# A change to a kernel

A Trainium2 kernel in Tile for eight cores. Each change is traced through the code before it is run; then its result is given, and at the end why.

## The inputs

From the reference program:

~~~python
D_MODEL = 1024
BATCH = 1
SEQ = 1024
DEPTH = 1
DEC_BATCH = 1
DEC_SEQ = 1024
PAST_LEN = 128
HEAD_DIM = 64
HEADS_PER_GROUP = 4
ATTN_PATTERNS = ((128, 1), (512, 4), (2048, 16))
N_ATTN_HEADS = HEADS_PER_GROUP * len(ATTN_PATTERNS)
ATTN_WIDTH = N_ATTN_HEADS * HEAD_DIM
ATTN_OUT_WIDTH = HEADS_PER_GROUP * HEAD_DIM
ROPE_DIM = HEAD_DIM // 4
ROPE_THETA = 500000.0
POOL_WINDOWS = (2, 4, 8, 16)
POOL_WIDTH = D_MODEL // 2
POOL_GROUP = POOL_WIDTH // len(POOL_WINDOWS)
IN_WIDTH = POOL_WIDTH + 3 * ATTN_WIDTH
D_FF = -(-8 * D_MODEL // (3 * 256)) * 256
BLOCK_Q = 64
NORM_EPS = 1e-6
kernel_name = "gated_pool_dilated_attn_encoder"
_drawn_inputs = setup_float32
def setup_float32(seed: int = 0) -> dict:
    key = jax.random.key(0)
    ks = jax.random.split(key, 18)
    f32 = jnp.float32
    def dense(k, shape, fan_in):
        return jax.random.normal(k, shape, f32) * (fan_in ** -0.5)
    def gain(k, shape):
        return 1.0 + 0.05 * jax.random.normal(k, shape, f32)
    return {
        "x_prompt": jax.random.normal(ks[0], (BATCH, SEQ, D_MODEL), f32),
        "x_sample": jax.random.normal(ks[1], (DEC_BATCH, DEC_SEQ, D_MODEL), f32),
        "norm_mix": gain(ks[2], (DEPTH, D_MODEL)),
        "w_in": dense(ks[3], (DEPTH, D_MODEL, IN_WIDTH), D_MODEL),
        "pool_maps": dense(ks[4], (DEPTH, len(POOL_WINDOWS), POOL_GROUP, POOL_GROUP), POOL_GROUP),
        "pool_scale": gain(ks[5], (DEPTH, POOL_WIDTH)),
        "w_up_pool": dense(ks[6], (DEPTH, POOL_WIDTH, D_MODEL), POOL_WIDTH),
        "w_up_attn": dense(ks[7], (DEPTH, ATTN_OUT_WIDTH, D_MODEL), ATTN_OUT_WIDTH),
        "w_gate": dense(ks[8], (DEPTH, D_MODEL, 2 * D_MODEL), D_MODEL),
        "b_gate": 0.02 * jax.random.normal(ks[9], (DEPTH, 2 * D_MODEL), f32),
        "w_out": dense(ks[10], (DEPTH, D_MODEL, D_MODEL), D_MODEL),
        "norm_ffn": gain(ks[11], (DEPTH, D_MODEL)),
        "w_ffn_gate": dense(ks[12], (DEPTH, D_MODEL, D_FF), D_MODEL),
        "w_ffn_up": dense(ks[13], (DEPTH, D_MODEL, D_FF), D_MODEL),
        "w_ffn_down": dense(ks[14], (DEPTH, D_FF, D_MODEL), D_FF),
        "norm_final": gain(ks[15], (D_MODEL,)),
    }
def setup_float32(seed=0):
    import zlib
    import numpy as np
    out = dict(_drawn_inputs(seed))
    spreads = {}
    factors = {'b_gate': 8.0}
    for name, (base, spread) in spreads.items():
        noise = np.random.default_rng([zlib.crc32(name.encode()), seed]).standard_normal(out[name].shape)
        drawn = base * np.exp(spread * noise) if base else spread * noise
        out[name] = __import__('jax').numpy.asarray(drawn.astype(out[name].dtype))
    for name, factor in factors.items():
        out[name] = (out[name] * factor).astype(out[name].dtype)
    return out
def setup_inputs():
    return {k: jnp.asarray(v).astype(jnp.bfloat16) for k, v in setup_float32(0).items()}
~~~

## The kernel

This version passes the check below.

~~~python
import numpy as np
import ml_dtypes
import concourse.bass as bass
from concourse import mybir
from concourse.kernels.custom_comms.mesh import tile_mesh_alltoall_device
from concourse.libnrt import PhysicalAddress, get_dma_mask_from_physical, logical_to_physical_core_id
BF = mybir.dt.bfloat16
F32 = mybir.dt.float32
ACT = mybir.ActivationFunctionType
ALU = mybir.AluOpType
GROUPS = [list(range(8))]
EPS = 1e-6
NEG = -1e30
def input_shard_spec():
    return {}
def _tables():
    half = 8
    inv = (500000.0 ** (-np.arange(half, dtype=np.float32) / half)).astype(np.float32)
    ang = np.arange(1024, dtype=np.float32)[:, None] * inv[None, :]
    cos, sin = np.cos(ang).T, np.sin(ang).T
    c = np.ones((128, 1024), np.float32)
    s = np.zeros((128, 1024), np.float32)
    rot = np.zeros((128, 128), np.float32)
    for b in (0, 64):
        c[b : b + 8] = cos
        c[b + 8 : b + 16] = cos
        s[b : b + 8] = sin
        s[b + 8 : b + 16] = sin
        for e in range(8):
            rot[b + e + 8, b + e] = -1.0
            rot[b + e, b + e + 8] = 1.0
    q = np.arange(128)[:, None]
    k = np.arange(256)[None, :]
    mid = np.where((k >= q) & (k <= q + 128), 0.0, NEG)
    first = np.where(np.abs(k - q) <= 64, 0.0, NEG)
    last = np.where(np.abs(k - 128 - q) <= 64, 0.0, NEG)
    k2 = np.arange(128)[None, :]
    m2 = np.where((q % 2) == (k2 % 2), 0.0, NEG)
    ident = np.eye(128)
    pos = np.arange(1024)
    icnt = np.zeros((4, 1024), np.float32)
    for i, w in enumerate((2, 4, 8, 16)):
        lo = np.clip(pos - w // 2, 0, 1024)
        hi = np.clip(pos + w // 2, 0, 1024)
        icnt[i] = 1.0 / (hi - lo).astype(np.float32)
    bf = ml_dtypes.bfloat16
    return (
        ident.astype(bf),
        np.concatenate([rot, mid, first, last, m2], axis=1).astype(bf),
        np.concatenate([c, s], axis=1)[[*range(16), *range(64, 80)]].astype(bf),
        icnt,
    )
def kernel(tc, ins, outs):
    nc = tc.nc
    E = mybir.EngineType
    pid = nc.partition_id(engines=[E.SP, E.DVE])
    with tc.manual_schedule(engines={E.PE, E.SP, E.Activation, E.DVE, E.Pool}):
        _body(tc, nc, pid, ins, outs)
def _body(tc, nc, pid, ins, outs):
    hh = pid & 3
    seq = pid >> 2
    idn_np, pack_np, cs_np, icnt_np = _tables()
    idn_d = nc.inline_tensor(idn_np)
    pack_d = nc.inline_tensor(pack_np)
    cs_d = nc.inline_tensor(cs_np)
    icnt_d = nc.inline_tensor(icnt_np)
    w_in = ins["w_in"][0]
    xs_d = (ins["x_prompt"][0], ins["x_sample"][0])
    with (
        tc.sbuf_pool(name="const", bufs=1) as cp,
        tc.sbuf_pool(name="act", bufs=1) as ap,
        tc.sbuf_pool(name="work", bufs=2) as wp,
        tc.sbuf_pool(name="wring", bufs=1) as rp,
        tc.tile_pool(name="dram", bufs=1, space=bass.MemoryType.DRAM) as dp,
        tc.psum_pool(name="ps", bufs=1) as pp,
    ):
        def bank(tag, dt=F32, shape=(128, 512)):
            return pp.tile(list(shape), dt, name="ps" + tag, tag=tag, bufs=2)
        def wtile(nm):
            return rp.tile([128, 4096], BF, name=nm, tag="wring", bufs=7)
        e_ctx = tc.sbuf_pool(name="early", bufs=1)
        ep = e_ctx.__enter__()
        warm = cp.tile([128, 1], F32, name="warm")
        nc.vector.memset(warm[:], 0.0)
        wz = cp.tile([128, 256], BF, name="wz")
        nc.vector.memset(wz[:], 0.0)
        x_seq = [ep.tile([128, 2, 1024], BF, name=f"x_seq{i}", tag=f"X{i}") for i in range(4)]
        vrow = [cp.tile([n, 128], BF, name=f"vrow{n}") for n in (128, 24)]
        nc.vector.memset(vrow[0][:], 0.0)
        idn = cp.tile([128, 128], BF, name="idn")
        nc.scalar.dma_start(idn[:], idn_d[:, :])
        nc.scalar.dma_start(vrow[0][0:8, :], ins["norm_mix"][0].rearrange("(m p) -> m p", p=128))
        ident = idn[:, 0:128]
        nc.scalar.activation(warm[:], warm[:], ACT.Exp)
        def load_x(*tiles):
            def go(x):
                for i in tiles:
                    nc.sync.dma_start(x_seq[i // 2][:, i % 2, :], x[128 * i : 128 * i + 128, :])
            with tc.If(seq < 1) as arm:
                go(xs_d[0])
            with arm.Else():
                go(xs_d[1])
        load_x(0, 1)
        wqkv = ep.tile([128, 8, 9, 64], BF, name="wqkv", tag="W")
        wq_src = w_in[:, 512:2816].rearrange(
            "(kt p) (t g hd e) -> p kt t g (hd e)", p=128, t=3, g=3, hd=4
        )
        col = hh * 64
        def wq_load(eng, sl, t, g):
            eng.dma_start(wqkv[:, :, sl, :], wq_src[:, :, t, g, bass.ds(col, 64)])
        for g in range(2):
            wq_load(nc.sync, 6 + g, 2, g)
        nc.gpsimd.dma_start(vrow[1][0:8, :], ins["norm_ffn"][0].rearrange("(m p) -> m p", p=128))
        nc.gpsimd.dma_start(vrow[1][8:24, :], ins["b_gate"][0].rearrange("(m p) -> m p", p=128))
        load_x(2)
        wq_load(nc.sync, 8, 2, 2)
        load_x(*range(3, 8))
        wq_load(nc.sync, 2, 0, 2)
        wq_load(nc.sync, 3, 1, 2)
        pack = cp.tile([128, 1024], BF, name="pack")
        nc.sync.dma_start(pack[:], pack_d[:, :])
        rotm = pack[:, 0:128]
        m_mid, m_first, m_last = (pack[:, 128 + 256 * i : 384 + 256 * i] for i in range(3))
        m2 = pack[:, 896:1024]
        cs = ep.tile([128, 2048], BF, name="cs")
        nc.gpsimd.memset(cs[:, 0:1024], 1.0)
        nc.gpsimd.memset(cs[:, 1024:2048], 0.0)
        for k in range(2):
            nc.sync.dma_start(cs[64 * k : 64 * k + 16, :], cs_d[16 * k : 16 * k + 16, :])
        wq_load(nc.sync, 0, 0, 0)
        wq_load(nc.sync, 1, 0, 1)
        wq_load(nc.sync, 4, 1, 0)
        wq_load(nc.sync, 5, 1, 1)
        xo = ap.tile([128, 2, 1024], BF, name="xo")
        for a in range(2):
            nc.sync.dma_start(xo[:, a, :], xs_d[a][bass.ds(pid * 128, 128), :])
        wpool = ep.tile([128, 8, 128], BF, name="wpool")
        nc.sync.dma_start(
            wpool[:],
            w_in.rearrange("(kt p) c -> p kt c", p=128)[:, :, bass.ds(hh * 128, 128)],
        )
        icnt = ep.tile([128, 1024], F32, name="icnt")
        nc.sync.dma_start(icnt[:], icnt_d[bass.ds(hh, 1), :].partition_broadcast(128))
        pmap = ep.tile([128, 128], BF, name="pmap")
        nc.sync.dma_start(
            pmap[:],
            ins["pool_maps"][0].rearrange("g c d -> (g c) d")[bass.ds(hh * 128, 128), :],
        )
        pscale = cp.tile([128, 1], BF, name="pscale")
        nc.sync.dma_start(
            pscale[:], ins["pool_scale"].rearrange("o (c u) -> (o c) u", u=1)[bass.ds(hh * 128, 128), :]
        )
        wg_src = ins["w_gate"][0].rearrange("(kt p) c -> p kt c", p=128)
        wg, wo = [], []
        def load_wg(i):
            t = wtile("wg")
            nc.sync.dma_start(
                t[:].rearrange("p (kt c) -> p kt c", kt=8), wg_src[:, :, 512 * i : 512 * i + 512]
            )
            wg.append(t)
        wo_src = ins["w_out"][0].rearrange("(kt p) c -> p kt c", p=128)
        def load_wo(i):
            t = wtile("wo")
            nc.sync.dma_start(
                t[:].rearrange("p (kt c) -> p kt c", kt=8), wo_src[:, :, 512 * i : 512 * i + 512]
            )
            wo.append(t)
        wua = ap.tile([128, 2, 1024], BF, name="wua")
        gfin = cp.tile([128, 1024], BF, name="gfin")
        load_wg(0)
        load_wg(1)
        neghalf = cp.tile([128, 1], F32, name="neghalf")
        nc.gpsimd.memset(neghalf[:], -0.5)
        def rstd(ss_ap, out=None):
            v = wp.tile([128, 1], F32, name="rv", tag="rv", bufs=4)
            r = wp.tile([128, 1], F32, name="rr", tag="rr", bufs=4)[:] if out is None else out
            nc.gpsimd.tensor_scalar(v[:], ss_ap, 1.0 / 1024, EPS, op0=ALU.mult, op1=ALU.add)
            nc.gpsimd.tensor_tensor(r, v[:], neghalf[:], op=ALU.pow)
            return r
        def sumsq(x_ap, dst):
            junk = wp.tile([128, 1024], BF, name="junk", tag="junk", bufs=1)
            nc.scalar.activation(junk[:, 0 : x_ap.shape[1]], x_ap, ACT.Square, accum_out=dst)
        def scaled(x_ap, r):
            d = wp.tile([128, 1024], BF, name="xn", tag="xn", bufs=1)
            nc.vector.tensor_scalar(d[:], x_ap, r, None, op0=ALU.mult)
            return d
        def scaled_T(d, gx, dst, mid=None, tags="AA"):
            for q in range(2):
                if q and mid:
                    mid()
                ps = bank(tags[q], BF, (128, 4, 128))
                for kt in range(4):
                    c0 = 128 * (4 * q + kt)
                    nc.tensor.transpose(ps[:, kt, :], d[:, c0 : c0 + 128], ident)
                nc.vector.tensor_tensor(
                    dst[:, 4 * q : 4 * q + 4, :], ps[:], gx[:, 4 * q : 4 * q + 4, :], op=ALU.mult
                )
        hT = ep.tile([128, 8, 1024], BF, name="hT")
        hO = ap.tile([128, 8, 256], BF, name="hO")
        vtok = ep.tile([128, 8, 3, 64], BF, name="vtok")
        vd = dp.tile([1024, 3, 64], BF, name="vd")
        ss_all = cp.tile([128, 12], F32, name="ss_all")
        gfT = cp.tile([128, 8], BF, name="gfT")
        bgh_t = cp.tile([128, 16], F32, name="bgh")
        bgh = bgh_t[:]
        q01 = ep.tile([128, 1024], BF, name="q01")
        k0, k1, k2 = (ep.tile([128, 1024], BF, name=f"k{g}") for g in range(3))
        q2 = ep.tile([128, 1024], BF, name="q2")
        rn = cp.tile([128, 8], F32, name="rn")
        rb = cp.tile([128, 8], BF, name="rb")
        rrow = ep.tile([128, 1024], BF, name="rrow")
        def norm_start(i, eng=nc.scalar):
            ss = ss_all[:, i : i + 1]
            if i >= 8:
                sumsq(xo[:, i - 8, :], ss)
                return xo[:, i - 8, :], rstd(ss)
            src = x_seq[i // 2][:, i % 2, :]
            if eng is nc.scalar:
                sumsq(src, ss)
            else:
                junk = wp.tile([128, 1024], BF, name="junk0", tag="xn", bufs=1)
                nc.vector.tensor_tensor_reduce(
                    junk[:], src, src, scale=1.0, scalar=0.0, op0=ALU.mult, op1=ALU.add, accum_out=ss
                )
            rstd(ss, rn[:, i : i + 1])
        def x_T(i):
            scaled_T(x_seq[i // 2][:, i % 2, :], gmx, hT[:, :, i * 128 : i * 128 + 128], None, "AC")
        def rstd_row(hf):
            ps = bank("MB"[hf])
            for j in range(4):
                nc.tensor.matmul(
                    ps[:, 128 * j : 128 * j + 128], lhsT=rb[:, 4 * hf + j : 4 * hf + j + 1].to_broadcast([128, 128]),
                    rhs=ident, start=True, stop=True,
                )
            nc.scalar.copy(rrow[:, 512 * hf : 512 * hf + 512], ps[:])
        def rstd_bf(hf):
            nc.gpsimd.tensor_copy(rb[:, 4 * hf : 4 * hf + 4], rn[:, 4 * hf : 4 * hf + 4])
        def scale_tables(hf):
            sl = slice(512 * hf, 512 * hf + 512)
            for c0 in (0, 1024):
                t = cs[:, c0 + 512 * hf : c0 + 512 * hf + 512]
                nc.vector.tensor_tensor(t, t, rrow[:, sl], op=ALU.mult)
        def v_mm(pv, i, c0, c1):
            for kt in range(8):
                nc.tensor.matmul(
                    pv[:, c0:c1], lhsT=hT[:, kt, i * 128 : i * 128 + 128],
                    rhs=wqkv[:, kt, 6:9, :].rearrange("p g e -> p (g e)")[:, c0:c1],
                    start=kt == 0, stop=kt == 7,
                )
        def v_out(pv, i):
            nc.scalar.activation(
                vtok[:, i], pv[:, 0:192].rearrange("p (g e) -> p g e", g=3), ACT.Copy, scale=rn[:, i : i + 1]
            )
        def vproj(i, tag="B"):
            pv = bank(tag)
            v_mm(pv, i, 0, 192)
            v_out(pv, i)
        rope_pending = []
        def qk_mm(hf, c):
            s0 = (0, 4, 2)[c]
            sl = slice(512 * hf, 512 * hf + 512)
            ps = bank("M")
            for kt in range(8):
                nc.tensor.matmul(
                    ps[:], lhsT=wqkv[:, kt, s0 : s0 + 2, :].rearrange("p a e -> p (a e)"), rhs=hT[:, kt, sl],
                    start=kt == 0, stop=kt == 7,
                )
            qb = ep.tile([128, 512], BF, name="qb", tag="qb", bufs=2)
            nc.scalar.copy(qb[:], ps[:])
            rope_pending.append((hf, c, qb))
        def rope():
            hf, c, qb = rope_pending.pop(0)
            sl = slice(512 * hf, 512 * hf + 512)
            pr = bank("C")
            nc.tensor.matmul(pr[:], lhsT=rotm, rhs=qb[:], start=True, stop=True)
            t1 = ep.tile([128, 512], BF, name="t1", tag="t1", bufs=2)
            t2 = ep.tile([128, 512], BF, name="t2", tag="t2", bufs=2)
            nc.vector.tensor_tensor(t1[:], qb[:], cs[:, sl], op=ALU.mult)
            nc.vector.tensor_tensor(t2[:], pr[:], cs[:, 1024 + 512 * hf : 1536 + 512 * hf], op=ALU.mult)
            q = (q01, None, q2)[c]
            if q:
                nc.vector.tensor_tensor(q[:, sl], t1[:], t2[:], op=ALU.add)
            if c == 1:
                nc.vector.tensor_tensor(k0[0:64, sl], t1[0:64], t2[0:64], op=ALU.add)
                nc.vector.tensor_tensor(k1[64:128, sl], t1[64:128], t2[64:128], op=ALU.add)
            if c == 2:
                nc.vector.tensor_tensor(k2[0:64, sl], t1[64:128], t2[64:128], op=ALU.add)
        vflat = vd[:].rearrange("n g e -> n (g e)")
        def vstore(hf):
            nc.sync.dma_start(
                vflat[512 * hf : 512 * hf + 512, :].rearrange("(t p) c -> p t c", p=128),
                vtok[:, 4 * hf : 4 * hf + 4].rearrange("p t g e -> p t (g e)"),
            )
        ones = ep.tile([128, 512], BF, name="ones")
        wps = bank("M")
        def spin(n):
            for _ in range(n):
                nc.tensor.matmul(wps[:, 0:256], lhsT=wz[:, 0:128], rhs=wz[:], start=True, stop=True)
        spin(10)
        gmx = ep.tile([128, 8, 128], BF, name="gmx")
        for q in range(2):
            ps = bank("C", F32, (128, 4, 128))
            nc.tensor.matmul(
                ps[:], lhsT=vrow[0][:], rhs=ident[:, 4 * q : 4 * q + 4].unsqueeze(2).to_broadcast([128, 4, 128]),
                start=True, stop=True,
            )
            if q:
                nc.scalar.copy(gmx[:, 4:8], ps[:])
            else:
                nc.vector.tensor_copy(gmx[:, 0:4], ps[:])
        def zero(k, rows):
            nc.gpsimd.memset(k[rows, :], 0.0)
        zero(k2, slice(64, 128))
        norm_start(0)
        norm_start(1)
        zero(k0, slice(64, 128))
        zero(k1, slice(0, 64))
        spin(3)
        x_T(0)
        spin(1)
        x_T(1)
        spin(3)
        pvs = [bank("B") for _ in range(2)]
        for g in range(2):
            for i in range(2):
                v_mm(pvs[i], i, 64 * g, 64 * g + 64)
        norm_start(2)
        x_T(2)
        for i in range(2):
            v_mm(pvs[i], i, 128, 192)
        for i in range(2):
            v_out(pvs[i], i)
        norm_start(3)
        rstd_bf(0)
        vproj(2, "M")
        x_T(3)
        norm_start(4)
        x_T(4)
        vproj(3)
        x_T(5)
        norm_start(5, nc.vector)
        vstore(0)
        norm_start(6)
        vproj(4)
        x_T(6)
        vproj(5)
        norm_start(7)
        rstd_bf(1)
        nc.gpsimd.memset(ones[:], 1.0)
        qk_mm(0, 2)
        rstd_row(0)
        scale_tables(0)
        x_T(7)
        vproj(6)
        rope()
        qk_mm(0, 0)
        vproj(7)
        st = [norm_start(8)]
        rope()
        qk_mm(0, 1)
        gps = bank("A", BF, (128, 1024))
        nc.tensor.transpose(gps[:, 0:24], vrow[1][:], ident[0:24, 0:24])
        nc.vector.tensor_copy(gfT[:], gps[:, 0:8])
        nc.vector.tensor_scalar(bgh, gps[:, 8:24], 0.5, None, op0=ALU.mult)
        rstd_row(1)
        scale_tables(1)
        st.append(norm_start(9))
        vstore(1)
        load_wg(2)
        v0 = ep.tile([128, 7, 64], BF, name="v0")
        nc.gpsimd.tensor_copy(v0[0:64], vtok[64:128, 0:7, 0, :])
        nc.gpsimd.tensor_copy(v0[64:128], vtok[0:64, 1:8, 0, :])
        v2 = ep.tile([128, 8, 64], BF, name="v2")
        nc.sync.dma_start(v2[:], vd[:, 2, :].rearrange("(i c) e -> i c e", c=8))
        v1 = ep.tile([128, 4, 2, 64], BF, name="v1")
        for b in range(2):
            nc.sync.dma_start(
                v1[:, :, b, :], vd[512 * b : 512 * b + 512, 1, :].rearrange("(p r) e -> p r e", r=4)
            )
        load_wg(3)
        wup = wtile("wup")
        nc.sync.dma_start(
            wup[:].rearrange("p (kt c) -> p kt c", kt=4),
            ins["w_up_pool"][0].rearrange("(kt p) c -> p kt c", p=128),
        )
        nc.sync.dma_start(wua[:], ins["w_up_attn"][0].rearrange("(kt p) c -> p kt c", p=128))
        load_wo(0)
        load_wo(1)
        xn = scaled(*st[0])
        qk_mm(1, 2)
        rope()
        st.pop(0)
        scaled_T(xn, gmx, hO[:, :, 0:128])
        xn = scaled(*st[0])
        qk_mm(1, 0)
        rope()
        st.pop(0)
        scaled_T(xn, gmx, hO[:, :, 128:256])
        qk_mm(1, 1)
        rope()
        u = ep.tile([128, 1024], F32, name="u", tag="X1")
        cum = ep.tile([128, 1048], F32, name="cum", tag="X0")
        nc.vector.memset(cum[:, 0:9], 0.0)
        pscale_f = cp.tile([128, 1], F32, name="pscale_f")
        nc.vector.tensor_copy(pscale_f[:], pscale[:])
        def pool_mm(hf):
            ps = bank("M")
            for kt in range(8):
                nc.tensor.matmul(
                    ps[:], lhsT=wpool[:, kt, :], rhs=hT[:, kt, 512 * hf : 512 * hf + 512],
                    start=kt == 0, stop=kt == 7,
                )
            sl = slice(512 * hf, 512 * hf + 512)
            nc.vector.tensor_tensor(u[:, sl], ps[:], rrow[:, sl], op=ALU.mult)
        def pool_scan(hf):
            nc.vector.tensor_tensor_scan(
                cum[:, 9 + 512 * hf : 521 + 512 * hf], ones[:], u[:, 512 * hf : 512 * hf + 512],
                initial=0.0 if hf == 0 else cum[:, 520:521], op0=ALU.mult, op1=ALU.add,
            )
        w2 = nc.s_assert_within(
            ((hh & 1) + 1) * (((hh >> 1) * 3) + 1), 1, 8,
            skip_runtime_bounds_check_because="a power of two picked by two bits of the core index",
        )
        w2c = nc.s_assert_within(8 - w2, 0, 7, skip_runtime_bounds_check_because="w2 is 1 to 8")
        df = ep.tile([128, 1024], F32, name="df", tag="X2")
        pooled = ep.tile([128, 1024], BF, name="pooled")
        def pool_tail():
            nc.vector.tensor_copy(cum[:, 1033:1041], cum[:, 1032:1033].to_broadcast([128, 8]))
        def pool_diff(hf):
            sl = slice(512 * hf, 512 * hf + 512)
            nc.vector.tensor_tensor(
                df[:, sl], cum[:, bass.ds(w2 + (8 + 512 * hf), 512)], cum[:, bass.ds(w2c + 512 * hf, 512)],
                op=ALU.subtract,
            )
        def pool_mean(hf):
            sl = slice(512 * hf, 512 * hf + 512)
            nc.gpsimd.tensor_tensor(df[:, sl], df[:, sl], icnt[:, sl], op=ALU.mult)
        def pool_sub(hf):
            sl = slice(512 * hf, 512 * hf + 512)
            nc.gpsimd.tensor_tensor(pooled[:, sl], df[:, sl], u[:, sl], op=ALU.subtract)
        mixp = ep.tile([128, 8, 128], BF, name="mixp")
        def pool_map(hf):
            ps = bank("C")
            nc.tensor.matmul(ps[:], lhsT=pmap[:], rhs=pooled[:, 512 * hf : 512 * hf + 512], start=True, stop=True)
            nc.scalar.activation(
                mixp[:, 4 * hf : 4 * hf + 4, :].rearrange("p t c -> p (t c)"), ps[:], ACT.Copy, scale=pscale_f[:]
            )
        th = ap.tile([128, 16, 256], BF, name="th")
        ga = ap.tile([128, 8, 256], BF, name="ga")
        pmx = ap.tile([128, 8, 128], BF, name="pmx")
        def gate_half(m, hf, tag="M"):
            wv = wg[m // 4][:].rearrange("p (kt c) -> p kt c", kt=8)
            if hf == 0:
                gate_ps[0] = bank(tag)
            ps = gate_ps[0]
            for kt in range(4 * hf, 4 * hf + 4):
                nc.tensor.matmul(
                    ps[:, 0:256], lhsT=wv[:, kt, 128 * (m % 4) : 128 * (m % 4) + 128], rhs=hO[:, kt, :],
                    start=kt == 0, stop=kt == 7,
                )
            if hf:
                nc.scalar.activation(th[:, m, :], ps[:, 0:256], ACT.Tanh, bias=bgh[:, m : m + 1], scale=0.5)
        gate_ps = [None]
        def gate(m, tag="M"):
            gate_half(m, 0, tag)
            gate_half(m, 1, tag)
        def a_up(m, tag="M"):
            wupv = wup[:].rearrange("p (kt c) -> p kt c", kt=4)
            pmv = pmx[:].rearrange("p (a g) t -> p g a t", a=2)
            ps = bank(tag)
            for kt in range(4):
                nc.tensor.matmul(
                    ps[:, 0:256], lhsT=wupv[:, kt, 128 * m : 128 * m + 128], rhs=pmv[:, kt],
                    start=kt == 0, stop=kt == 3,
                )
            nc.scalar.copy(ga[:, m, :], ps[:, 0:256])
        def plus_one(m0, m1):
            nc.gpsimd.tensor_scalar(th[:, m0:m1, :], th[:, m0:m1, :], 1.0, None, op0=ALU.add)
        def ga_mul(m0, m1):
            nc.vector.scalar_tensor_tensor(
                ga[:, m0:m1, :], th[:, m0:m1, :], 1.0, ga[:, m0:m1, :], op0=ALU.add, op1=ALU.mult
            )
        prt = ep.tile([128, 3, 8, 66], F32, name="prt")
        og = [prt[:, 0], *(ep.tile([128, 8, 66], F32, name=f"og{g}")[:] for g in (1, 2))]
        jobs = []
        q2v = q2[:].rearrange("e (i c) -> e c i", c=8)
        k2v = k2[:].rearrange("e (i c) -> e c i", c=8)
        for c in range(8):
            jobs.append((2, c, q2v[:, c], k2v[:, c], m2, [v2[:, c, :]]))
        q1v = q01[:].rearrange("e (j r) -> e r j", r=4)
        k1v = k1[:].rearrange("e (j r) -> e r j", r=4)
        for b in range(2):
            for r in range(4):
                jobs.append(
                    (1, b * 4 + r, q1v[:, r, 128 * b : 128 * b + 128], k1v[:, r, :], (m_first, m_last)[b],
                     [v1[:, r, 0, :], v1[:, r, 1, :]])
                )
        for i in range(8):
            q_ap = q01[:, 128 * i : 128 * i + 128]
            if i == 0:
                jobs.append((0, i, q_ap, k0[:, 0:256], m_first, [vtok[:, 0, 0, :], vtok[:, 1, 0, :]]))
            elif i == 7:
                jobs.append((0, i, q_ap, k0[:, 768:1024], m_last, [vtok[:, 6, 0, :], vtok[:, 7, 0, :]]))
            else:
                jobs.append(
                    (0, i, q_ap, k0[:, 128 * i - 64 : 128 * i + 192], m_mid, [v0[:, i - 1, :], v0[:, i, :]])
                )
        sps, pes, pTs = {}, {}, {}
        po_now = [None]
        def at_S(p):
            n = jobs[2 * p][4].shape[1]
            ps = bank("B", F32, (128, 2, 256))
            for i in range(2):
                _, _, q_ap, k_ap, _, _ = jobs[2 * p + i]
                nc.tensor.matmul(ps[:, i, 0:n], lhsT=q_ap, rhs=k_ap, start=True, stop=True)
            sps[p] = ps
        def at_P(p):
            n = jobs[2 * p][4].shape[1]
            ps = sps.pop(p)
            sm = ep.tile([128, 2, 256], F32, name="sm", tag="sm", bufs=3)
            pe = ep.tile([128, 2, 256], BF, name="pe", tag="pe", bufs=4)
            for i in range(2):
                g, t, _, _, mask, _ = jobs[2 * p + i]
                nm = og[g][:, t, 65:66]
                nc.vector.tensor_tensor_reduce(
                    sm[:, i, 0:n], ps[:, i, 0:n], mask, scale=-0.125, scalar=1e38,
                    op0=ALU.add, op1=ALU.min, accum_out=nm,
                )
                nc.scalar.activation(
                    pe[:, i, 0:n], sm[:, i, 0:n], ACT.Exp, bias=nm, scale=-1.0, accum_out=og[g][:, t, 64:65]
                )
            pes[p] = pe
        def at_T(p):
            n = len(jobs[2 * p][5])
            pe = pes.pop(p)
            tp = bank("A", BF, (128, 4, 128))
            for i in range(2):
                for c in range(n):
                    nc.tensor.transpose(tp[:, i * n + c, :], pe[:, i, 128 * c : 128 * c + 128], ident)
            pT = ep.tile([128, 4, 128], BF, name="pT", tag="pT", bufs=2)
            nc.vector.tensor_copy(pT[:, 0 : 2 * n, :], tp[:, 0 : 2 * n, :])
            pTs[p] = pT
        def at_AV(p):
            pT = pTs.pop(p)
            if p % 2 == 0:
                po_now[0] = bank("C", F32, (128, 4, 64))
            po = po_now[0]
            for i in range(2):
                g, t, _, _, _, vs = jobs[2 * p + i]
                n = len(vs)
                for c, v in enumerate(vs):
                    nc.tensor.matmul(
                        po[:, t % 4, :], lhsT=pT[:, i * n + c, :], rhs=v, start=c == 0, stop=c == n - 1
                    )
            if p % 2:
                nc.scalar.copy(og[g][:, t - 3 : t + 1, 0:64], po[:])
        scr = [None, dp.tile([1024, 66], F32, name="scr1"), dp.tile([1024, 66], F32, name="scr2")]
        def tok_out(g, b=0):
            if g == 2:
                nc.sync.dma_start(scr[2][:].rearrange("(i c) e -> i c e", c=8), og[2])
            else:
                half = scr[1][512 * b : 512 * b + 512, :]
                nc.sync.dma_start(half.rearrange("(p r) e -> p r e", r=4), og[1][:, 4 * b : 4 * b + 4, :])
        def tok_in(g, b=0):
            if g == 2:
                nc.sync.dma_start(prt[:, 1], scr[2][:].rearrange("(t p) e -> p t e", p=128))
            else:
                half = scr[1][512 * b : 512 * b + 512, :]
                nc.sync.dma_start(prt[:, 2, 4 * b : 4 * b + 4, :], half.rearrange("(t p) e -> p t e", p=128))
        mrg = ep.tile([128, 8, 64], BF, name="mrg")
        V = nc.vector
        cw = cp.tile([128, 3, 8], F32, name="cw")
        cd = cp.tile([128, 3, 8], F32, name="cd")
        cm = cp.tile([128, 2, 8], F32, name="cm")
        big = [ep.tile([128, 3, 4, 64], BF, name=f"big{k}") for k in range(2)]
        def weights():
            V.tensor_reduce(
                cm[:, 0], prt[:, :, :, 65].rearrange("p s t -> p t s"), axis=mybir.AxisListType.X, op=ALU.min
            )
            V.tensor_tensor(
                cw[:], cm[:, 0].unsqueeze(1).to_broadcast([128, 3, 8]), prt[:, :, :, 65], op=ALU.subtract
            )
            nc.scalar.activation(cw[:], cw[:], ACT.Exp)
        def den():
            V.tensor_tensor(cd[:], cw[:], prt[:, :, :, 64], op=ALU.mult)
            V.tensor_reduce(cm[:, 1], cd[:].rearrange("p s t -> p t s"), axis=mybir.AxisListType.X, op=ALU.add)
            V.reciprocal(cm[:, 1], cm[:, 1])
            V.tensor_tensor(cw[:], cw[:], cm[:, 1].unsqueeze(1).to_broadcast([128, 3, 8]), op=ALU.mult)
        def weigh(k):
            sl = slice(4 * k, 4 * k + 4)
            V.tensor_tensor(
                big[k][:], prt[:, :, sl, 0:64], cw[:, :, sl].unsqueeze(3).to_broadcast([128, 3, 4, 64]), op=ALU.mult
            )
        def total(k, j):
            dst = mrg[:, 4 * k : 4 * k + 4] if j == 2 else big[k][:, 0]
            V.tensor_tensor(dst, big[k][:, 0], big[k][:, j], op=ALU.add)
        fg_src = ins["w_ffn_gate"][0].rearrange("(kt p) c -> p kt c", p=128)
        fu_src = ins["w_ffn_up"][0].rearrange("(kt p) c -> p kt c", p=128)
        fgu = []
        def load_fgu(j):
            t = wtile("fgu")
            tv = t[:].rearrange("p (u kt c) -> p u kt c", u=2, kt=8)
            first = nc.sync.dma_start(tv[:, 0], fg_src[:, :, 256 * j : 256 * j + 256])
            nc.sync.dma_start(tv[:, 1], fu_src[:, :, 256 * j : 256 * j + 256])
            fgu.append(tv)
            return first
        def a2a_pool():
            tile_mesh_alltoall_device(tc, pmx[:], mixp[:], replica_groups=GROUPS)
        NQ = len(jobs) // 4
        side = {
            1: [lambda: pool_scan(0)],
            2: [lambda: tok_out(2), lambda: pool_scan(1), pool_tail],
            3: [
                lambda: pool_diff(0), lambda: pool_mean(0), lambda: pool_sub(0), lambda: pool_diff(1), lambda: pool_mean(1), lambda: pool_sub(1),
                lambda: tok_out(1, 0), lambda: tok_in(2),
            ],
            4: [lambda: tok_out(1, 1), lambda: tok_in(1, 0), lambda: tok_in(1, 1)],
            6: [
                a2a_pool,
                weights, den, lambda: weigh(0), lambda: weigh(1), lambda: total(0, 1), lambda: total(1, 1),
                lambda: total(0, 2), lambda: total(1, 2), lambda: plus_one(8, 11),
            ],
        }
        def halves(*ms):
            return [lambda m=m, hf=hf: gate_half(m, hf) for m in ms for hf in range(2)]
        fill = [
            [lambda: pool_mm(0), rope, *halves(0)], [lambda: pool_mm(1), *halves(1)], halves(2, 3), halves(4, 5), halves(6, 7),
            [*halves(8), lambda: pool_map(0), *halves(9)], [lambda: pool_map(1), *halves(10)],
        ]
        cut = ((4, 4), (2, 3), (2, 3), (2, 3), (2, 3), (2, 3), (2, 2))
        gates = list(range(11, 16))
        for q in range(NQ + 1):
            if q < NQ:
                at_S(2 * q)
                at_S(2 * q + 1)
            for i in range(2):
                if q < NQ:
                    at_P(2 * q + i)
                if q > 0:
                    at_T(2 * q - 2 + i)
            todo = fill[q]
            n0, n1 = cut[q]
            for i, part in enumerate((todo[:n0], todo[n0:n1], todo[n1:])):
                for fn in part:
                    fn()
                if q > 0 and i < 2:
                    at_AV(2 * q - 2 + i)
            for fn in side.get(q, ()):
                fn()
        mrv = ap.tile([128, 8, 64], BF, name="mrv")
        tile_mesh_alltoall_device(tc, mrv[:], mrg[:], replica_groups=GROUPS)
        e_ctx.__exit__(None, None, None)
        l_ctx = tc.sbuf_pool(name="late", bufs=1, reuse_waits="tile")
        lp = l_ctx.__enter__()
        fd_src = ins["w_ffn_down"][0].rearrange("(ft p) c -> p ft c", p=128)
        fd = []
        def gates_up_to(n):
            while len(gates) > n:
                m = gates.pop(0)
                gate(m, "MC"[len(gates) % 2])
                plus_one(m, m + 1)
        gates_up_to(2)
        for m in range(8):
            a_up(m, "CM"[m % 2])
            if m % 4 == 3:
                ga_mul(m - 3, m + 1)
        gates_up_to(1)
        last = gates.pop(0)
        gate_half(last, 0, "B")
        mT = [ap.tile([128, 256], BF, name=f"mT{kt}") for kt in range(2)]
        tps = [bank("A", BF, (128, 2, 128)) for _ in range(2)]
        for kt in range(2):
            for a in range(2):
                nc.tensor.transpose(
                    tps[kt][:, a, :],
                    mrv[:, 4 * a + 2 * kt : 4 * a + 2 * kt + 2, :].rearrange("p s e -> p (s e)"),
                    ident,
                )
        nc.vector.tensor_copy(mT[0][:].rearrange("p (a t) -> p a t", a=2), tps[0][:])
        mT_copy = nc.scalar.copy(mT[1][:].rearrange("p (a t) -> p a t", a=2), tps[1][:])
        gate_half(last, 1)
        plus_one(last, last + 1)
        for j in range(11):
            first = load_fgu(j)
            if j == 0:
                tc.add_manual_dep(
                    first.ins, mT_copy.ins.name,
                    mybir.DependencyInfo(mybir.DependencyClass.Sync, mybir.DependencyReason.DATA),
                    reason="the exchange goes first on the DMA engines",
                )
        for j in range(6):
            n = 4 if j < 5 else 2
            t = lp.tile([128, n, 1024], BF, name=f"fd{j}")
            nc.sync.dma_start(t[:], fd_src[:, 4 * j : 4 * j + n, :])
            fd.append(t)
        nc.sync.dma_start(gfin[:], ins["norm_final"][:].unsqueeze(0).partition_broadcast(128))
        mixT = lp.tile([128, 8, 256], BF, name="mixT")
        for m in range(0, 8, 2):
            ps = bank("MC"[m // 2 % 2], F32, (128, 2, 256))
            for i in range(2):
                for kt in range(2):
                    nc.tensor.matmul(
                        ps[:, i, :], lhsT=wua[:, kt, 128 * (m + i) : 128 * (m + i) + 128], rhs=mT[kt][:],
                        start=kt == 0, stop=kt == 1,
                    )
            gb = wp.tile([128, 2, 256], BF, name="gb", tag="gb", bufs=3)
            if m == 0:
                nc.vector.tensor_tensor(gb[:], ps[:], th[:, 8:10, :], op=ALU.mult)
            else:
                nc.scalar.copy(gb[:], ps[:])
                nc.vector.tensor_tensor(gb[:], gb[:], th[:, 8 + m : 10 + m, :], op=ALU.mult)
            nc.vector.tensor_tensor(mixT[:, m : m + 2, :], gb[:], ga[:, m : m + 2, :], op=ALU.add)
        x2b = lp.tile([128, 2, 1024], BF, name="x2b")
        h2T = lp.tile([128, 8, 256], BF, name="h2T")
        sf = cp.tile([128, 2, 3], F32, name="sf")
        dg = []
        gfx = lp.tile([128, 8, 128], BF, name="gfx")
        nc.gpsimd.tensor_copy(gfx[:], gfT[:].unsqueeze(2).to_broadcast([128, 8, 128]))
        def w_out(a, hf, kts, ps):
            wv = wo[hf][:].rearrange("p (kt c) -> p kt c", kt=8)
            for kt in kts:
                nc.tensor.matmul(
                    ps[:], lhsT=mixT[:, kt, 128 * a : 128 * a + 128], rhs=wv[:, kt, :],
                    start=kt == 0, stop=kt == 7,
                )
        def resid(a, hf, ps):
            sl = slice(512 * hf, 512 * hf + 512)
            nc.vector.scalar_tensor_tensor(
                x2b[:, a, sl], ps[:], 0.5, xo[:, a, sl], op0=ALU.mult, op1=ALU.add
            )
            sumsq(x2b[:, a, sl], sf[:, a, hf : hf + 1])
        def norm2(a):
            nc.gpsimd.tensor_tensor(sf[:, a, 2:3], sf[:, a, 0:1], sf[:, a, 1:2], op=ALU.add)
            dg.append(scaled(x2b[:, a, :], rstd(sf[:, a, 2:3])))
        ps2 = [bank(tag) for tag in "MC"]
        for kts in (range(2), range(2, 4)):
            for hf in range(2):
                w_out(0, hf, kts, ps2[hf])
        for hf in range(2):
            w_out(0, hf, range(4, 8), ps2[hf])
            resid(0, hf, ps2[hf])
        norm2(0)
        ps = bank("M")
        w_out(1, 0, range(8), ps)
        resid(1, 0, ps)
        ps = bank("C")
        w_out(1, 1, range(4), ps)
        scaled_T(dg[0], gfx, h2T[:, :, 0:128])
        w_out(1, 1, range(4, 8), ps)
        resid(1, 1, ps)
        norm2(1)
        actT = lp.tile([128, 22, 256], BF, name="actT")
        def ffn_block(f, t0, t1):
            n = t1 - t0
            tv = fgu[f // 2]
            cl = slice(128 * (f % 2), 128 * (f % 2) + 128)
            pg = bank("MC"[f % 2])
            for w in range(2):
                for kt in range(8):
                    nc.tensor.matmul(
                        pg[:, 256 * w : 256 * w + n], lhsT=tv[:, w, kt, cl], rhs=h2T[:, kt, t0:t1],
                        start=kt == 0, stop=kt == 7,
                    )
            sg = wp.tile([128, 256], BF, name="sg", tag="sg", bufs=3)
            nc.scalar.activation(sg[:, 0:n], pg[:, 0:n], ACT.Silu)
            nc.vector.tensor_tensor(actT[:, f, t0:t1], pg[:, 256 : 256 + n], sg[:, 0:n], op=ALU.mult)
        for f in range(4):
            if f == 3:
                scaled_T(dg[1], gfx, h2T[:, :, 128:256])
            ffn_block(f, 0, 128)
        for f in range(4):
            ffn_block(f, 128, 256)
        for f in range(4, 22):
            ffn_block(f, 0, 256)
        evs = [wtile("every")[:].rearrange("p (r f) -> p r f", r=8) for _ in range(4)]
        for ev in evs:
            nc.gpsimd.memset(ev[:, 1:8, :], 0.0)
        nc.scalar.activation(warm[:], warm[:], ACT.Sqrt)
        rall = cp.tile([128, 2, 8], F32, name="rall")
        nc.vector.memset(rall[:], 0.0)
        def to_first(cc, pieces, waits=()):
            for arm in tc.SwitchCoreId([mybir.EngineType.Pool], n=256):
                lg, node = arm.logical, arm.node_id_4
                rank = lg % 8
                phys = [logical_to_physical_core_id(lg - rank + r, node, trn_type="TRN2") for r in range(8)]
                masks = [get_dma_mask_from_physical(phys[r], phys[0]) for r in range(8)]
                to = PhysicalAddress.from_phys(phys[0], node_id=node)
                if rank:
                    for sem, slots in pieces:
                        cc.remote_dma(
                            slots(rank), slots(0), remote_sem=sem, pid=to.pnc, routing_id=to.rid,
                            dma_engine_mask=masks[rank],
                        )
                else:
                    if not waits:
                        cc.wait_entry_barrier(synchronizes=[])
                    each = sum(bin(m).count("1") for m in masks[1:])
                    for sem, n, acquire in waits:
                        cc.wait_inc(sem, n * each, acquire=acquire)
        ALL = slice(0, 128)
        def store(a, hf, r0, r1, P=ALL):
            nc.sync.dma_start(
                outs[a][0].rearrange("(r p) f -> p r f", p=128)[P, r0:r1, 512 * hf : 512 * hf + 512],
                evs[2 * a + hf][P, r0:r1, :], cond=pid < 1, bounds_check="skip_entire_dma",
            )
        def pieces_of(a, P, c0, c1):
            hf, d0 = c0 // 512, c0 % 512
            return lambda k: evs[2 * a + hf][P, k, d0 : d0 + c1 - c0]
        def piece_out(cc, a, P, sems, s3, i, c0, c1, total, last):
            junk = wp.tile([128, 1024], BF, name="junk", tag="junk", bufs=1)
            nc.scalar.activation(junk[P, 0 : c1 - c0], total, ACT.Square, accum_out=s3[P, i : i + 1])
            nc.vector.tensor_tensor(pieces_of(a, P, c0, c1)(0), total, gfin[P, c0:c1], op=ALU.mult)
            if i < last:
                prev = EPS if i == 0 else s3[P, i - 1 : i]
                nc.vector.tensor_scalar(
                    s3[P, i : i + 1], s3[P, i : i + 1], 1.0 / 1024, prev, op0=ALU.mult, op1=ALU.add
                )
                to_first(cc, [(sems[c0 // 512], pieces_of(a, P, c0, c1))])
        def finish_sends(cc, a, P, sems, s3, cuts):
            last = len(cuts) - 1
            low = sum(c1 <= 512 for _, c1 in cuts)
            sd = wp.tile([128, 1], F32, name="sd", tag="sd")
            nc.scalar.activation(
                sd[P], s3[P, last : last + 1], ACT.Sqrt, scale=1.0 / 1024, bias=s3[P, last - 1 : last]
            )
            nc.vector.reciprocal(rall[P, a, 0:1], sd[P])
            y = lp.tile([128, 1024], BF, name="y", tag="y", bufs=2)
            for hf in range(2):
                nc.vector.tensor_scalar(
                    y[P, 512 * hf : 512 * hf + 512], evs[2 * a + hf][P, 0, :], rall[P, a, 0:1], None, op0=ALU.mult
                )
            nc.sync.dma_start(
                outs[a][0][P, :], y[P, :], cond=pid < 1, bounds_check="skip_entire_dma"
            )
            to_first(
                cc,
                [(sems[2], lambda k: rall[P, a, k : k + 1]), (sems[1], pieces_of(a, P, *cuts[last]))],
                [(sems[0], low, [evs[2 * a][P]]), (sems[2], 1, [rall[P, a]]),
                 (sems[1], len(cuts) - low, [evs[2 * a + 1][P]])],
            )
        def finish_rows(a, P):
            for hf, r0, r1 in ((0, 1, 2), (0, 2, 4), (0, 4, 6), (0, 6, 8), (1, 1, 4), (1, 4, 8)):
                for k in range(r0, r1):
                    ev = evs[2 * a + hf][P, k, :]
                    if k in ((2, 6), (2, 5))[hf]:
                        nc.scalar.activation(ev, ev, ACT.Copy, scale=rall[P, a, k : k + 1])
                    else:
                        nc.vector.tensor_scalar(ev, ev, rall[P, a, k : k + 1], None, op0=ALU.mult)
                store(a, hf, r0, r1, P)
        def down_rows(cc, a, cuts, sems):
            x3 = lp.tile([128, 1024], F32, name="x3", tag="x3", bufs=1)
            s3 = wp.tile([128, 6], F32, name="s3", tag="s3", bufs=3)
            for i, (c0, c1) in enumerate(cuts):
                ps = bank("MC"[i % 2])[:, 0 : c1 - c0]
                for f in range(22):
                    nc.tensor.matmul(
                        ps, lhsT=actT[:, f, 128 * a : 128 * a + 128], rhs=fd[f // 4][:, f % 4, c0:c1],
                        start=f == 0, stop=f == 21,
                    )
                nc.vector.tensor_tensor(x3[:, c0:c1], ps, x2b[:, a, c0:c1], op=ALU.add)
                piece_out(cc, a, ALL, sems, s3, i, c0, c1, x3[:, c0:c1], len(cuts) - 1)
            finish_sends(cc, a, ALL, sems, s3, cuts)
        oT = [[lp.tile([128, 128], BF, name=f"oT{h}{k}") for k in range(2)] for h in range(2)]
        for h in range(2):
            for k in range(2):
                nc.gpsimd.memset(oT[h][k][:], 0.0)
        class Half:
            def __init__(self, cc, h, cuts, sems):
                self.cc, self.h, self.cuts, self.sems = cc, h, cuts, sems
                self.P = slice(64 * h, 64 * h + 64)
                self.s3 = wp.tile([128, 6], F32, name="s3", tag="s3", bufs=3)
                self.last = len(cuts) - 1
            def chunk(self, c):
                t0 = 128 + 64 * self.h
                ps = bank("AB"[c % 2])
                for f in range(22):
                    nc.tensor.matmul(
                        ps[:, 0:64], lhsT=fd[f // 4][:, f % 4, 128 * c : 128 * c + 128],
                        rhs=actT[:, f, t0 : t0 + 64], start=f == 0, stop=f == 21,
                    )
                nc.scalar.copy(oT[self.h][c % 2][:, 64 * self.h : 64 * self.h + 64], ps[:, 0:64])
            def back(self, c, c0, pt):
                out = pt[:, 128 * c - c0 : 128 * c - c0 + 128]
                nc.tensor.matmul(out, lhsT=ident, rhs=x2b[:, 1, 128 * c : 128 * c + 128], start=True, stop=False)
                nc.tensor.matmul(out, lhsT=oT[self.h][c % 2][:], rhs=ident, start=False, stop=True)
            def run(self, i0, i1):
                for i in range(i0, i1):
                    c0, c1 = self.cuts[i]
                    pt = bank("MC"[i % 2])[:, 0 : c1 - c0]
                    cs_ = list(range(c0 // 128, c1 // 128))
                    for n, c in enumerate(cs_):
                        self.chunk(c)
                        if n:
                            self.back(cs_[n - 1], c0, pt)
                        elif self.pending:
                            self.pending()
                    def rest(i=i, c0=c0, c1=c1, pt=pt, c=cs_[-1]):
                        self.back(c, c0, pt)
                        piece_out(self.cc, 1, self.P, self.sems, self.s3, i, c0, c1, pt[self.P], self.last)
                    self.pending = rest
            pending = None
            def flush(self):
                self.pending()
                self.pending = None
        with tc.collective(replica_groups=GROUPS, sems=9, shared_outs=[*evs, rall[:]]) as cc:
            down_rows(cc, 0, [(0, 512), (512, 1024)], cc.sems[0:3])
            cuts = [(0, 256), (256, 512), (512, 768), (768, 896), (896, 1024)]
            h0 = Half(cc, 0, cuts, cc.sems[3:6])
            h0.run(0, 2)
            finish_rows(0, ALL)
            h0.run(2, 5)
            h0.flush()
            finish_sends(cc, 1, h0.P, h0.sems, h0.s3, cuts)
            h1 = Half(cc, 1, cuts, cc.sems[6:9])
            h1.run(0, 2)
            finish_rows(1, h0.P)
            h1.run(2, 5)
            h1.flush()
            finish_sends(cc, 1, h1.P, h1.sems, h1.s3, cuts)
            finish_rows(1, h1.P)
        l_ctx.__exit__(None, None, None)
~~~

## The check

Each version is built for the chip and then run in the instruction-level simulator with its race detector on. The run must end, and the outputs must be finite and agree with the reference within bounds. A version can fail by a data race, a semaphore race, a deadlock, NaN or inf, wrong values, a read of memory that it has not written, or a refusal by the build. The simulator fills memory that was never written with NaN and refuses most reads of bytes that still belong to an earlier tile. Tile gives a tile its slot at its first write; tiles of one tag take their slots in the order in which the code first writes them, while other ready work may be reordered; a deadlock over slots is found when the kernel is built.

## Change 1, to the kernel above

~~~diff
--- before.py
+++ after.py
@@ -838,11 +838,13 @@
                 [(sems[0], low, [evs[2 * a][P]]), (sems[2], 1, [rall[P, a]]),
                  (sems[1], len(cuts) - low, [evs[2 * a + 1][P]])],
             )
-        def finish_rows(a, P):
+        def finish_rows(a, P, hfs, act):
             for hf, r0, r1 in ((0, 1, 2), (0, 2, 4), (0, 4, 6), (0, 6, 8), (1, 1, 4), (1, 4, 8)):
+                if hf not in hfs:
+                    continue
                 for k in range(r0, r1):
                     ev = evs[2 * a + hf][P, k, :]
-                    if k in ((2, 6), (2, 5))[hf]:
+                    if act and k in ((2, 6), (2, 5))[hf]:
                         nc.scalar.activation(ev, ev, ACT.Copy, scale=rall[P, a, k : k + 1])
                     else:
                         nc.vector.tensor_scalar(ev, ev, rall[P, a, k : k + 1], None, op0=ALU.mult)
@@ -860,9 +862,9 @@
                 nc.vector.tensor_tensor(x3[:, c0:c1], ps, x2b[:, a, c0:c1], op=ALU.add)
                 piece_out(cc, a, ALL, sems, s3, i, c0, c1, x3[:, c0:c1], len(cuts) - 1)
             finish_sends(cc, a, ALL, sems, s3, cuts)
-        oT = [[lp.tile([128, 128], BF, name=f"oT{h}{k}") for k in range(2)] for h in range(2)]
+        oT = [[lp.tile([128, 128], BF, name=f"oT{h}{k}") for k in range(3)] for h in range(2)]
         for h in range(2):
-            for k in range(2):
+            for k in range(3):
                 nc.gpsimd.memset(oT[h][k][:], 0.0)
         class Half:
             def __init__(self, cc, h, cuts, sems):
@@ -870,6 +872,7 @@
                 self.P = slice(64 * h, 64 * h + 64)
                 self.s3 = wp.tile([128, 6], F32, name="s3", tag="s3", bufs=3)
                 self.last = len(cuts) - 1
+                self.queue = []
             def chunk(self, c):
                 t0 = 128 + 64 * self.h
                 ps = bank("AB"[c % 2])
@@ -878,44 +881,38 @@
                         ps[:, 0:64], lhsT=fd[f // 4][:, f % 4, 128 * c : 128 * c + 128],
                         rhs=actT[:, f, t0 : t0 + 64], start=f == 0, stop=f == 21,
                     )
-                nc.scalar.copy(oT[self.h][c % 2][:, 64 * self.h : 64 * self.h + 64], ps[:, 0:64])
-            def back(self, c, c0, pt):
-                out = pt[:, 128 * c - c0 : 128 * c - c0 + 128]
+                nc.scalar.copy(oT[self.h][c % 3][:, 64 * self.h : 64 * self.h + 64], ps[:, 0:64])
+            def back(self, c):
+                i = next(i for i, (c0, c1) in enumerate(self.cuts) if c0 <= 128 * c < c1)
+                c0, c1 = self.cuts[i]
+                if 128 * c == c0:
+                    self.pt = bank("MC"[i % 2])[:, 0 : c1 - c0]
+                out = self.pt[:, 128 * c - c0 : 128 * c - c0 + 128]
                 nc.tensor.matmul(out, lhsT=ident, rhs=x2b[:, 1, 128 * c : 128 * c + 128], start=True, stop=False)
-                nc.tensor.matmul(out, lhsT=oT[self.h][c % 2][:], rhs=ident, start=False, stop=True)
-            def run(self, i0, i1):
-                for i in range(i0, i1):
-                    c0, c1 = self.cuts[i]
-                    pt = bank("MC"[i % 2])[:, 0 : c1 - c0]
-                    cs_ = list(range(c0 // 128, c1 // 128))
-                    for n, c in enumerate(cs_):
-                        self.chunk(c)
-                        if n:
-                            self.back(cs_[n - 1], c0, pt)
-                        elif self.pending:
-                            self.pending()
-                    def rest(i=i, c0=c0, c1=c1, pt=pt, c=cs_[-1]):
-                        self.back(c, c0, pt)
-                        piece_out(self.cc, 1, self.P, self.sems, self.s3, i, c0, c1, pt[self.P], self.last)
-                    self.pending = rest
-            pending = None
-            def flush(self):
-                self.pending()
-                self.pending = None
+                nc.tensor.matmul(out, lhsT=oT[self.h][c % 3][:], rhs=ident, start=False, stop=True)
+                if 128 * c + 128 == c1:
+                    piece_out(self.cc, 1, self.P, self.sems, self.s3, i, c0, c1, self.pt[self.P], self.last)
+            def run(self, c0, c1, lag):
+                for c in range(c0, c1):
+                    self.chunk(c)
+                    self.queue.append(c)
+                    if len(self.queue) > lag:
+                        self.back(self.queue.pop(0))
+                while len(self.queue) > lag:
+                    self.back(self.queue.pop(0))
         with tc.collective(replica_groups=GROUPS, sems=9, shared_outs=[*evs, rall[:]]) as cc:
             down_rows(cc, 0, [(0, 512), (512, 1024)], cc.sems[0:3])
             cuts = [(0, 256), (256, 512), (512, 768), (768, 896), (896, 1024)]
-            h0 = Half(cc, 0, cuts, cc.sems[3:6])
-            h0.run(0, 2)
-            finish_rows(0, ALL)
-            h0.run(2, 5)
-            h0.flush()
-            finish_sends(cc, 1, h0.P, h0.sems, h0.s3, cuts)
-            h1 = Half(cc, 1, cuts, cc.sems[6:9])
-            h1.run(0, 2)
-            finish_rows(1, h0.P)
-            h1.run(2, 5)
-            h1.flush()
-            finish_sends(cc, 1, h1.P, h1.sems, h1.s3, cuts)
-            finish_rows(1, h1.P)
+            before = 0, ALL
+            for h in range(2):
+                half = Half(cc, h, cuts, cc.sems[3 + 3 * h : 6 + 3 * h])
+                half.run(0, 4, 2)
+                finish_rows(*before, (0,), False)
+                half.run(4, 6, 2)
+                finish_rows(*before, (1,), False)
+                half.run(6, 8, 1)
+                half.run(8, 8, 0)
+                finish_sends(cc, 1, half.P, half.sems, half.s3, cuts)
+                before = 1, half.P
+            finish_rows(*before, (0, 1), True)
         l_ctx.__exit__(None, None, None)
~~~

### Trace

1. The hunks in order.
- `finish_rows(a, P, hfs, act)`: filters by `hf`, and with `act` False sends every row to VectorE. Touches `evs`, `rall`, and `store`.
- `oT`: three tiles per half instead of two, tag by name, all zeroed by GpSimd memset.
- `Half.__init__`: adds `self.queue`.
- `chunk`: writes `oT[h][c % 3]`; PSUM tags "AB"[c % 2].
- `back`: finds the cut, allocates the "MC" bank at the first chunk of a cut, and calls `piece_out` at the last chunk.
- `run(c0, c1, lag)`: chunk indices instead of cut indices; `pending` and `flush` go.
- Collective body: a loop over the halves, with `finish_rows` split by `hf` and, before its final call, the `hf` 1 part placed later.

2. Index trace of `run(0, 4, 2)`. c=0: chunk 0, queue [0]. c=1: chunk 1, queue [0,1]. c=2: chunk 2, length 3 > 2, back(0). c=3: chunk 3, back(1). The queue is [2,3] at the end. `run(4, 6, 2)`: chunk 4, back(2); chunk 5, back(3). `run(6, 8, 1)`: chunk 6, queue [4,5,6], back(4), leaving [5,6]; chunk 7, queue [5,6,7], back(5), leaving [6,7]; then the while loop, 2 > 1, back(6), leaving [7]. `run(8, 8, 0)`: the for loop is empty; back(7). All eight backs run once, in order.

3. Is `oT` overwritten before it is read? Chunk c writes slot c % 3; the previous user is chunk c-3. Chunk 3 is issued before back(1) but after back(0), which read slot 0. Chunk 4 writes slot 1 after back(1). Chunk 5 writes slot 2 after back(2). Chunk 6 writes slot 0 after back(3); chunk 7 writes slot 1 after back(4). In program order each read precedes the rewrite, and Tile's access history orders write after read. Closed.

4. The zero columns. `out` is `ident.T @ x2b` plus `oT.T @ ident`. `oT` has written columns 64h to 64h+63 and zero elsewhere by the memset over all three k. Each copy writes the same columns, so the other half stays zero. `oT[h][2]` is written by `for k in range(3)` before its first read. Slots 0 to 2 have distinct names, so distinct tags; growth is 2 tiles of 256 bytes per partition, 512 bytes in all in `lp`. The late-pool total is formed for the visible tiles: fd 22·2048=45056, mixT 4096, x2b 4096, h2T 4096, gfx 2048, actT 11264, y 4096, x3 4096, oT 1024 then 1536, about 80 KB. The ring is 7·8192=57344, and `ap` is xo 4096, hO 4096, wua 4096, th 8192, ga 4096, pmx 2048, mrv 1024, mT 1024, about 28 KB; `cp` and `wp` add about 15 KB. The total is near 180 KB, under 208 KiB. The early pool, which shares that space, is unchanged.

5. PSUM banks. Tags M, A, B, C have two slots each: eight banks. `back` allocates cut i at its first chunk: cut 0 M (chunks 0,1), cut 1 C (2,3), cut 2 M (4,5), cut 3 C (chunk 6), cut 4 M (chunk 7). `128 * c == c0` holds for c = 0, 2, 4, 6, 7. `self.pt` is kept until `128 * c + 128 == c1`, at c = 1, 3, 5, 6, 7. Each cut's `piece_out` runs before the next `self.pt` is set, so no stale tile. `bank` gives slots by first write; M's third user (cut 4) waits for cut 0's readers, already issued. No cycle there.

6. PSUM accumulation in one bank: cut 0 has two groups in columns 0–127 and 128–255. Each is start then stop, issued back to back on TensorE: start(c0), stop(c0), then start(c1), stop(c1). The Trainium skill's PSUM page says a later `first_mm` clears bits over the whole bank but not data, and only an open group suffers. Group 0 is closed before group 1 starts, and between them chunk 2 or 3 writes A or B banks. Closed.

7. `piece_out` operand order. `s3[P, i-1:i]` is read for piece i; the calls go i = 0..4 in order. `finish_sends` reads `s3` column 4 and column 3 with last = 4; piece 4 only squares. All five calls precede `finish_sends`, since `run(8, 8, 0)` empties the queue. Same arithmetic as before.

8. Semaphores. `cc.sems[3 + 3 * h : 6 + 3 * h]` gives [3:6] and [6:9]. Low pieces use `sems[0]`: cuts 0 and 1, `low` = 2; high ones `sems[1]`: cuts 2, 3 and, at the end, 4, which is 3 = `len(cuts) - low`. Sends per rank and waits are unchanged. Are the sends in the same order on every rank? The code is shared by all ranks.

9. Does the first use of the remote data follow the wait? `finish_rows(0, ALL, ...)` follows `finish_sends(cc, 0, ...)` in code, in which rank 0 runs `wait_inc(..., acquire=[evs[2a][P]])`, `[rall[P, a]]` and the high evs. Those are on Pool, and acquisition gives the later VectorE access its order. In the change it comes after `half.run(0, 4, 2)`. So nothing reads before the acquire.

10. Does a row's remote write get disturbed by moved rows? In half h=0, `finish_rows(0, ALL)` touches `evs[0]`, `evs[1]`, and half pieces write `evs[2]`, `evs[3]`: disjoint tiles. In h=1, `finish_rows(1, slice(0,64))` touches partitions 0–63 of `evs[2]`, `evs[3]`, while `piece_out` for h1 writes and sends 64–127 of row 0, and remote cores write 64–127 of rows 1–7. Disjoint bytes. `rall[P, 1]` for half 1 is on partitions 64–127, again disjoint.

11. Is the entry barrier affected? `if not waits: cc.wait_entry_barrier(...)` is on rank 0 in the first piece sends. The first `to_first` is in `down_rows`, unchanged. In the old code, h0's first pieces went out with cut 0 `pending` called in cut 1's first chunk and cut 1's after `finish_rows(0, ALL)`; now cut 0 goes at back(1) before `finish_rows`, and cut 1 at back(3) between its `hf` 0 and `hf` 1 calls. Could the Pool order matter against the Sync store? Stores have their own queue, and in the moved calls, with `act` False, they read what VectorE wrote. No wait on rank 0's Pool depends on them, and for their data peers' sends wait only on local evs row 0.

12. Is there a cycle through slots? `junk` (bufs=1, tag "junk") rotates between `piece_out` calls on ScalarE only; sd has bufs=2. `s3` has bufs=3 and three users: down_rows, h0, h1, created in that order. `Half(h=1)` is now created after `finish_sends` of h0, as before. `y` has bufs=2 and three users; the third waits on the first's DMA out. No change.

13. `finish_rows` with `act` False: `nc.vector.tensor_scalar(ev, ev, rall[P, a, k:k+1], None, op0=ALU.mult)` with BF in and out in SBUF, fp32 pointer scalar, already used for other k. Same start partition for `ev` and `rall`: 0, or 0 for slice(0,64), and 64 for the last. In-place with exact overlap, not partial. Legal. Final call `(0, 1), True` equals the old form for P = 64:128. Every (hf, r0, r1) of the six tuples is covered once per half: hf 0 by `(0,)`, hf 1 by `(1,)`.

14. Python names: `before = 0, ALL` then `finish_rows(*before, (0,), False)` fills four parameters. `half.P` is set in `__init__`. The generator in `back` rebinds `i` and `c0` in its own scope and reads `c` from the function; `self.cuts` is the iterated argument. Inside the collective, `h` shadows an outer loop name that is done. `chunk` reads `fd` and `actT` unchanged.

15. Race between `chunk` and `back`'s operands: `piece_out` reads `pt[self.P]`, a PSUM slice of partitions 64h onward, with VectorE multiply by `gfin[P]` and ScalarE square. Both read one PSUM bank × quadrant, but Tile serializes same-bank pairs of different engines. TensorE's next bank is another slot. Closed.

16. Weighing. The riskiest new access is chunk c's write of `oT[h][c % 3]` under a lag of two; it closes with `if len(self.queue) > lag: self.back(self.queue.pop(0))`, which reads chunk c-3 before chunk c is issued. The moved `finish_rows` remains behind `finish_sends` with its `acquire`. The internals of `tc.collective` are left out, but counts and order per semaphore are unchanged. The forecast is a pass.

Verdict before the run: it passes the check (chance of passing: 88 in 100).

### Result

The version passed the check.

## Why change 1 passed

A near version read memory that it had not written, or went out of bounds:

~~~text
concourse.bass_interp.WorkerFailure: Worker process crashed during simulation: 4 (exit code 1), 5 (exit code 1), 6 (exit code 1), 7 (exit code 1), 8 (exit code 1)
Worker 4 raised RuntimeError: Attempt to read data for sbuf tensor s3_2837 (id: 231) accessed memory that's uninitialized
(The other workers' errors are in this exception's `raised`, and on stderr.)
~~~

From that version to this one:

~~~diff
--- before.py
+++ after.py
@@ -897,6 +897,8 @@
                     self.chunk(c)
                     self.queue.append(c)
-                    while len(self.queue) > lag:
+                    if len(self.queue) > lag:
                         self.back(self.queue.pop(0))
+                while len(self.queue) > lag:
+                    self.back(self.queue.pop(0))
         with tc.collective(replica_groups=GROUPS, sems=9, shared_outs=[*evs, rall[:]]) as cc:
             down_rows(cc, 0, [(0, 512), (512, 1024)], cc.sems[0:3])
~~~

The change could break most easily at the drain of the last chunk. `finish_sends` runs `nc.scalar.activation` on `s3[P, last : last + 1]`, column 4, with column 3 as bias. Column 4 is written only by `accum_out=s3[P, i : i + 1]` in the `piece_out` that `back(7)` calls.

`half.run(6, 8, 1)` leaves [7] in the queue. `half.run(8, 8, 0)` has an empty `for c in range(c0, c1)`, so only a loop after it can take chunk 7 out. The added `while len(self.queue) > lag` does that, and `piece_out` for cut 4 then precedes `finish_sends`.

In the near version the `while` stood inside the `for`, so the call did nothing. `back(7)` never ran, and the message names `s3_2837` as uninitialized. It names no column and no reading instruction, but by the code the only read of an unwritten `s3` column is that activation, and half 0's comes first. The rule is the check's refusal of unwritten reads, together with the code's loop shape. In the kernel before the change, `h0.flush()` and `h1.flush()` did this work.

The three `oT` slots also hold: chunk c is issued after `back(c-3)` in each trip. The later `finish_rows` calls stay behind the `acquire=` lists of `cc.wait_inc`.

On a chip. No chip run of this version is shown, and a pass in the simulator leaves that open.

The trace in hindsight. The forecast was right. Step 2 decided it: it ran `run(8, 8, 0)` by hand, found the `for` empty and still reached `back(7)`, which only the trailing `while` gives; step 7 tied all five pieces to `finish_sends`.

Step 6, "chunk 2 or 3 writes A or B banks": between `back(0)` and `back(1)` only chunk 3 comes, in B.

Step 7, "piece 4 only squares": this holds for its `s3` column, but the piece also multiplies by `gfin` into `evs`.

Step 9, "Those are on Pool": `cc.wait_inc` executes nothing by default; the acquired buffers' later accesses wait.

Step 11, "peers' sends wait only on local evs row 0": `finish_sends` also sends `rall[P, a, 0:1]`, so that send waits on the reciprocal.

Step 16 names the `oT` rewrite as riskiest, while the near run broke at the drain. It left `tc.collective` internals open; the pass settles that doubt for the simulator.

To carry over. When a software-pipelined loop's flush is replaced by a lag argument, run the final call with an empty range by hand and check that the drain sits outside the loop and precedes the reader of the last result.
